# A change to a kernel

A Trainium2 kernel in Tile. Each change is traced through the code before it is run; then its result is given, and at the end why.

## The inputs

From the reference program:

~~~python
D_MODEL = 2048
BATCH = 1
SEQ = 256
DEPTH = 2
N_EVEN = (DEPTH + 1) // 2
N_ODD = DEPTH // 2
DN_ALPHA = (2.0 * DEPTH) ** 0.25
DN_BETA = (8.0 * DEPTH) ** -0.25
LN_EPS = 1e-5
CS_BLOCK = 128
POOL_WIDTH = D_MODEL // 2
POOL_WINDOWS = (2, 4, 8, 16)
POOL_GROUPS = len(POOL_WINDOWS)
POOL_GROUP_DIM = POOL_WIDTH // POOL_GROUPS
SB_HEADS = 8
SB_HEAD_DIM = (D_MODEL - POOL_WIDTH) // SB_HEADS
SB_WIDTH = SB_HEADS * SB_HEAD_DIM
SB_BLOCK = 128
EVEN_IN = POOL_WIDTH + 3 * SB_WIDTH
EVEN_MIX = POOL_WIDTH + SB_WIDTH
SGU_WIDTH = D_MODEL
SGU_GROUPS = 8
SGU_GROUP_DIM = SGU_WIDTH // SGU_GROUPS
SGU_CHUNK = 128
ODD_IN = 2 * SGU_WIDTH
FFN_DIM = 5632
N_EXPERTS = 8
TOP_K = 2
EXPERT_DIM = 1408
kernel_name = 'hybrid_pool_stickbreak_sgu_moe_deepnorm'
_first_inputs = setup_inputs
_narrow_inputs = setup_inputs
~~~

The reference program's inputs, by name, type and shape:

~~~text
x: float32 [1, 256, 2048]
even_w_in: float32 [1, 2048, 4096]
even_pool_w: float32 [1, 4, 256, 256]
even_pool_scale: float32 [1, 1024]
even_w_out: float32 [1, 2048, 2048]
even_ln1_g: float32 [1, 2048]
even_ln1_b: float32 [1, 2048]
even_ffn_w_gu: float32 [1, 2048, 11264]
even_ffn_w_down: float32 [1, 5632, 2048]
even_ln2_g: float32 [1, 2048]
even_ln2_b: float32 [1, 2048]
odd_w_in: float32 [1, 2048, 4096]
odd_sgu_ln_g: float32 [1, 2048]
odd_sgu_ln_b: float32 [1, 2048]
odd_sgu_w: float32 [1, 8, 128, 128]
odd_sgu_b: float32 [1, 8, 128]
odd_w_out: float32 [1, 2048, 2048]
odd_ln1_g: float32 [1, 2048]
odd_ln1_b: float32 [1, 2048]
odd_router: float32 [1, 2048, 8]
odd_moe_w_gu: float32 [1, 8, 2048, 2816]
odd_moe_w_down: float32 [1, 8, 1408, 2048]
odd_ln2_g: float32 [1, 2048]
odd_ln2_b: float32 [1, 2048]
~~~

## The kernel

This version passes the check below. Parts that the changes do not touch are left out, as marked.

~~~python
import math
from contextlib import ExitStack
import numpy as np
import concourse.bass as bass
import concourse.tile as tile
from concourse import mybir
F32 = mybir.dt.float32
F32R = mybir.dt.float32r
BF16 = mybir.dt.bfloat16
I32 = mybir.dt.int32
AF = mybir.ActivationFunctionType
ALU = mybir.AluOpType
AX = mybir.AxisListType
P = 128
D = 2048
KC = D // P
NT = 2
CB = 512
NCB = D // CB
WINDOWS = (2, 4, 8, 16)
NEXP = 8
FF_BLOCKS = 5632 // CB
EXP_W = (512, 512, 384)
EXP_KC = 1408 // P
# ... lines 25 to 28 left out
C_LT = 128
C_ONE = 256
# ... lines 31 to 49 left out
    pos = np.arange(2 * P)
    for g, w in enumerate(WINDOWS):
        cnt = np.minimum(pos + 1, w).astype(np.float32)
# ... lines 53 to 59 left out
class Trunk:
    def __init__(self, ctx, tc, i, out):
        self.ctx, self.tc, self.nc, self.i, self.out = ctx, tc, tc.nc, i, out
    def pool(self, name, bufs=1, side=None, space=None):
        kw = {} if space is None else {"space": space}
        return self.tc.tile_pool(name=name, bufs=bufs, side=side, **kw)
    def acc(self):
        return self.pacc.tile([P, CB], F32, tag="acc", name="acc")
    def ps(self):
# ... lines 69 to 87 stand in the diff
        mm(acc, xh, wl, start=False, stop=False)
        mm(acc, xl, wh, start=False, stop=last)
    def blocks(self, groups, lhs, tiles, w=CB):
        accs = {t: self.acc() for t in tiles}
        n = sum(g[2] for g in groups)
        k0 = 0
        for wh, wl, kc in groups:
            for t in tiles:
                for j in range(kc):
                    k = k0 + j
                    xh, xl = lhs(k, t)
                    self.mm3(accs[t][:, :w], xh, xl, wh[:, j, :], wl[:, j, :], k == 0, k == n - 1)
            k0 += kc
        return accs
    def block(self, groups, lhs, t, w=CB):
# ... lines 103 to 109 stand in the diff
            self.nc.tensor.transpose(ps[:, j * P:(j + 1) * P], src[:, j * P:(j + 1) * P], self.ident)
        return ps
# ... lines 112 to 120 stand in the diff
    def rstd(self, stats):
        nc, s = self.nc, self.psm
        mv = s.tile([P, 2], F32, tag="mv", name="mv", bufs=4)
        nc.vector.bn_aggr(mv, stats)
        v = s.tile([P, 1], F32, tag="lnv", name="lnv", bufs=4)
        y = s.tile([P, 1], F32, tag="lny", name="lny", bufs=4)
        q = s.tile([P, 1], F32, tag="lnq", name="lnq", bufs=4)
        nc.vector.tensor_scalar(v, mv[:, 1:2], EPS, None, ALU.add)
        nc.vector.tensor_scalar(y.bitcast(I32), v.bitcast(I32), -0.5, RSQRT_MAGIC, ALU.mult, ALU.add)
# ... lines 130 to 136 stand in the diff
        self.nc.vector.scalar_tensor_tensor(r, mean, -1.0, rstd, ALU.mult, ALU.mult)
        return r
    def ln_apply(self, x, mean, rstd, G, B, out=None):
        v = self.nc.vector
        v.scalar_tensor_tensor(x, x, mean, G, ALU.subtract, ALU.mult)
        v.scalar_tensor_tensor(x if out is None else out, x, rstd, B, ALU.mult, ALU.add)
    def add_stats(self, t, n, acc, stats, first):
        nc = self.nc
        hs = self.h[t][:, n * CB:(n + 1) * CB]
        if first:
            nc.vector.scalar_tensor_tensor(hs, hs, ALPHA, acc, ALU.mult, ALU.add)
        else:
            nc.vector.tensor_tensor(hs, hs, acc, ALU.add)
        if stats is not None:
            nc.vector.bn_stats(stats[:, n, :], hs)
# ... lines 152 to 157 stand in the diff
            xl = self.unit("xl")
            for q in range(2):
                n = half * 2 + q
                hs = self.h[t][:, n * CB:(n + 1) * CB]
                nc.vector.tensor_scalar(hs, hs, mean, rstd, ALU.subtract, ALU.mult)
                ps = self.transpose4(hs).rearrange("p (c t) -> p c t", c=4)
                f = self.pln.tile([P, 4, P], F32, tag="lnT", name="lnT")
                for j in range(4):
                    c = n * 4 + j
                    nc.scalar.activation(f[:, j, :], ps[:, j, :], AF.Identity, bias=bc[:, c:c + 1],
                                         scale=gc[:, c:c + 1])
                self.split_evac(f, xh[:, q * 4:q * 4 + 4, :], xl[:, q * 4:q * 4 + 4, :])
# ... lines 170 to 180 stand in the diff
            xh, xl = xT[t, k // 8]
            return xh[:, k % 8, :], xl[:, k % 8, :]
        return lhs
    def even_mixer(self):
        nc, i = self.nc, self.i
        xT = {}
        first = []
        def load_x(t, half):
            xh, xl = self.unit("x0h"), self.unit("x0l")
            raw = self.praw.tile([P, 8, P], F32, tag="raw", name="xraw")
            nc.sync.dma_start(raw, i["xT"][t, half].rearrange("p (k n) -> p k n", k=8))
            for q in range(2):
                qs = slice(q * 4, q * 4 + 4)
                self.split_evac(raw[:, qs, :], xh[:, qs, :], xl[:, qs, :])
            xT[t, half] = (xh, xl)
        for kg in range(4):
# ... lines 197 to 202 left out
        lhs = self.lhs_of(xT)
# ... lines 204 to 284 left out
    def pool_mixer(self, n, t):
        nc, pa = self.nc, self.pa
        mm = nc.tensor.matmul
# ... lines 288 to 291 left out
        hi, lo = self.mixP[t]
        for gl in range(2):
# ... lines 294 to 296 left out
            for c in range(2):
# ... lines 298 to 301 left out
                else:
                    mm(o, self.p[0][:, cs], self.band[:, bo + P:bo + 256], start=c == 0, stop=False,
                       skip_group_check=True)
                    mm(o, self.p[1][:, cs], self.band[:, bo + 256:bo + 384], start=False, stop=True,
                       skip_group_check=True)
# ... lines 307 to 309 left out
            for d in range(2):
                for c in range(2):
                    mm(y[:, d * P:(d + 1) * P], self.poolw[:, g, c, d * P:(d + 1) * P], dT[:, c, :],
                       start=d == 0 and c == 0, stop=c == 1, skip_group_check=True)
            for d in range(2):
                ch = g * 2 + d
                sc = self.pscale[:, ch:ch + 1]
                ys = y[:, d * P:(d + 1) * P]
# ... lines 318 to 332 stand in the diff
        lhs = self.lhs_of(xT)
        stats = [self.stats_tile() for _ in range(NT)]
        with self.pool("ffn", side="right") as pf:
            def gate_up(j):
                accs = {}
                hT = {}
                for u in range(2):
# ... lines 340 to 345 stand in the diff
            def down(j, hT, last):
                groups = [(*self.load_split(i["even_ffn_down"][j, n], 4, CB), 4) for n in range(NCB)]
                order = [(t, n) for t in range(NT) for n in range(NCB)] if last else \
                        [(t, n) for n in range(NCB) for t in range(NT)]
                G = B = None
                if last:
                    G, B = self.load_gb(i["even_ln2_g"], i["even_ln2_b"])
                for t, n in order:
                    acc = self.block([groups[n]], lambda k, t: (hT[t][0][:, k, :], hT[t][1][:, k, :]), t)
# ... lines 355 to 364 stand in the diff
            G, B = down(FF_BLOCKS - 1, prev, True)
        return stats, G, B
    def swiglu(self, pf, gate, up, w, nch, tag):
        nc = self.nc
        s = self.pln.tile([P, CB], F32, tag="lnT", name="silu")
        nc.scalar.activation(s[:, :w], gate[:, :w], AF.Silu)
        nc.vector.tensor_tensor(s[:, :w], s[:, :w], up[:, :w], ALU.mult)
        ps = self.transpose4(s, nch)
# ... lines 373 to 379 stand in the diff
        lhs = self.lhs_of(xT)
        mix = {}
        with self.pool("sgu", side="right") as pg:
            wT = pg.tile([P, 8, P], F32, tag="sguw", name="sguw", bufs=1)
            bB = pg.tile([P, 8, P], F32, tag="sgub", name="sgub", bufs=1)
# ... lines 385 to 390 stand in the diff
                groups = [(*self.load_split(i["odd_w_in"][n, kg], 4, CB), 4) for kg in range(4)]
                if n == 1:
                    nc.sync.dma_start(wT, i["odd_sgu_w"].rearrange("p (g t) -> p g t", g=8))
# ... lines 394 to 401 stand in the diff
                    acc = self.block(groups, lhs, t)
# ... lines 403 to 409 stand in the diff
                                vs = v[t, q // 2][:, (q % 2) * CB:(q % 2 + 1) * CB]
                                self.ln_apply(vs, mean, rstd, G[q], B[q])
                                ps = self.ps()
                                for j in range(4):
                                    c = q * 4 + j
                                    nc.tensor.matmul(ps[:, j * P:(j + 1) * P],
# ... lines 416 to 425 left out
                    else:
                        q = n - 4
                        u = pg.tile([P, CB], F32, tag="sguu", name="sguu", bufs=2)
                        nc.scalar.activation(u, acc, AF.Gelu_apprx_tanh)
                        ps = self.transpose4(u).rearrange("p (c t) -> p c t", c=4)
                        m = self.pln.tile([P, 4, P], F32, tag="lnT", name="sgum")
                        cs = slice((q % 2) * 4, (q % 2) * 4 + 4)
                        nc.vector.tensor_tensor(m, ps, mT[t, q // 2][:, cs, :], ALU.mult)
                        if q % 2 == 0:
                            mix[t, q // 2] = (self.unit("mxh"), self.unit("mxl"))
# ... lines 436 to 545 stand in the diff
        i8 = self.c[:, C_IOTA8:C_IOTA8 + NEXP]
        idx = small("idx", 1)
        ohs = []
        for r in range(2):
            if r == 0:
                vec.tensor_scalar(eq, logits, m8[:, 0:1], None, ALU.is_equal)
            else:
                vec.scalar_tensor_tensor(eq, logits, m8[:, 1:2], ohs[0], ALU.is_equal, ALU.is_gt)
            vec.tensor_tensor(eq, eq, i8, ALU.mult)
            vec.tensor_reduce(idx, eq, AX.X, ALU.min)
            oh = small(f"oh{r}")
            vec.tensor_scalar(oh, i8, idx, None, ALU.is_equal)
            ohs.append(oh)
        ex = small("ex", 1)
        w1 = small("w1", 1)
        w2 = small("w2", 1)
        vec.tensor_tensor(ex, m8[:, 1:2], m8[:, 0:1], ALU.subtract)
        nc.scalar.activation(ex, ex, AF.Exp)
        vec.tensor_scalar(w1, ex, 1.0, None, ALU.add)
        vec.reciprocal(w1, w1)
# ... lines 566 to 582 stand in the diff
                else:
# ... lines 584 to 605 stand in the diff
                   skip_group_check=True)
            DT = pm.tile([P, NT, P], F32R, tag="DT", name="DT", bufs=3)
            pv = ps.rearrange("p (a b) -> p a b", a=2)
            nc.scalar.copy(DT, pv[:, :, 0:P])
            gs = pm.tile([P, 1], F32, tag="gs", name="gs", bufs=4)
# ... lines 611 to 617 stand in the diff
        def lhs(k, t):
            ts = slice(p * P, (p + 1) * P)
            return xe[k // 4, 0][:, k % 4, ts], xe[k // 4, 1][:, k % 4, ts]
        hT = []
        for b, w in enumerate(EXP_W):
            accs = []
            for u in range(2):
                groups = []
                for kg in range(4):
                    if b < 2:
# ... lines 628 to 646 stand in the diff
            yl = pm.tile([P, CB], F32R, tag="yl", name="yl", bufs=1)
            nc.scalar.mul(yh, acc, gs)
            nc.vector.scalar_tensor_tensor(yl, acc, gs, yh.bitcast(F32), ALU.mult, ALU.subtract)
            for t in range(NT):
                ps = self.ps()
                nc.tensor.matmul(ps, DT[:, t, :], yh, start=True, stop=False)
                nc.tensor.matmul(ps, DT[:, t, :], yl, start=False, stop=True)
                self.add_stats(t, n, ps, None if stats is None else stats[t], first)
# ... lines 655 to 661 stand in the diff
        pc = e(self.pool("const"))
        self.psm = e(self.pool("small"))
        self.pln = e(self.pool("ln", 2))
        self.praw = e(self.pool("raw", 4))
        self.pw = e(self.pool("w", 4))
        self.punit = e(self.pool("units", 18))
# ... lines 668 to 673 stand in the diff
        nc.scalar.preload_act_table_set("natural_log_exp_and_others")
        mlhs = self.even_mixer()
        ph = e(self.pool("h", side="right"))
        self.h = [ph.tile([P, D], F32, tag=f"h{t}", name=f"h{t}") for t in range(NT)]
        for t in range(NT):
            nc.sync.dma_start(self.h[t], i["x"][t * P:(t + 1) * P, :])
        stats, G, B = self.out_proj(i["even_w_out"], mlhs, i["even_ln1_g"], i["even_ln1_b"])
        xT = {}
        for t in range(NT):
            self.ln_to_lhs(t, stats[t], 0, xT)
        stats, G, B = self.ffn(xT, G, B)
        xT = {}
# ... lines 686 to 693 stand in the diff
def pack_cols(w, cols, kgroups, width):
    kc = w.shape[0] // (P * kgroups)
    v = np.stack([w[:, c:c + width] for c in cols])
    v = v.reshape(len(cols), kgroups, kc, P, width)
    return np.ascontiguousarray(v.transpose(0, 1, 3, 2, 4)).reshape(len(cols), kgroups, P, kc * width)
def layouts(x, even_w_in, even_pool_w, even_pool_scale, even_w_out, even_ln1_g, even_ln1_b,
            even_ffn_w_gu, even_ffn_w_down, even_ln2_g, even_ln2_b,
# ... lines 701 to 709 left out
    cols = [3072, 3584, 1024, 2048, 1536, 2560, 0, 512]
# ... lines 711 to 716 left out
    for n, v in (("even_ln1_g", even_ln1_g), ("even_ln1_b", even_ln1_b), ("even_ln2_g", even_ln2_g),
                 ("even_ln2_b", even_ln2_b), ("odd_ln1_g", odd_ln1_g), ("odd_ln1_b", odd_ln1_b),
                 ("odd_ln2_g", odd_ln2_g), ("odd_ln2_b", odd_ln2_b),
                 ("odd_sgu_ln_g", odd_sgu_ln_g), ("odd_sgu_ln_b", odd_sgu_ln_b)):
        a[n] = np.ascontiguousarray(v[0])
    ff = FF_BLOCKS * CB
    cols = [c for j in range(FF_BLOCKS) for c in (j * CB, ff + j * CB)]
    a["even_ffn_gu"] = pack_cols(even_ffn_w_gu[0], cols, 4, CB).reshape(FF_BLOCKS, 2, 4, P, 4 * CB)
    wd = even_ffn_w_down[0].reshape(FF_BLOCKS, 4, P, NCB, CB)
# ... lines 726 to 732 stand in the diff
    a["odd_router"] = np.ascontiguousarray(
        odd_router[0].reshape(KC, P, NEXP).transpose(1, 0, 2)).reshape(P, KC * NEXP)
    ed = EXP_KC * P
    gu = odd_moe_w_gu[0]
# ... lines 737 to 743 stand in the diff
    nc = bacc.Bacc("TRN2", target_bir_lowering=False, num_devices=1, dynamic_dma_scratch_size=1024)
    i = {n: nc.dram_tensor(f"in_{n}_dram", s, F32, kind="ExternalInput").ap() for n, s in shapes.items()}
    out = nc.dram_tensor("out_0_dram", (NT * P, D), F32, kind="ExternalOutput").ap()
    with tile.TileContext(nc) as tc:
        trunk_kernel(tc, i, out)
# ... lines 749 to 755 left out
~~~

## The check

Each version is built for the chip and then run in the instruction-level simulator with its race detector on. The run must end, and the outputs must be finite and agree with the reference within bounds. A version can fail by a data race, a semaphore race, a deadlock, NaN or inf, wrong values, a read of memory that it has not written, or a refusal by the build. The simulator fills memory that was never written with NaN and refuses most reads of bytes that still belong to an earlier tile. Tile gives a tile its slot at its first write; tiles of one tag take their slots in the order in which the code first writes them, while other ready work may be reordered; a deadlock over slots is found when the kernel is built.

## Change 1, to the kernel above

~~~diff
--- before.py
+++ after.py
@@ -69,19 +69,32 @@
         return self.pps.tile([P, CB], F32, tag="ps", name="ps")
     def unit(self, name, dt=F32R, shape=None):
         return self.punit.tile(shape or [P, 8, P], dt, tag="unit", name=name)
-    def load_split(self, src, kc, w, parts=1):
+    def after(self, ins, fence):
+        if fence is not None:
+            self.tc.add_manual_dep(ins.ins, fence.ins.name, mybir.DependencyInfo(
+                mybir.DependencyClass.NoSync, mybir.DependencyReason.DATA), reason="order")
+    def load_raw(self, src, kc, w, parts=1, tiles=None):
+        src = src.rearrange("p (k n) -> p k n", k=kc)
+        if tiles is None:
+            raw = self.praw.tile([P, kc, w], F32, tag="raw", name="raw")
+            tiles = [raw[:, q:q + kc // parts, :] for q in range(0, kc, kc // parts)]
+        step = kc // len(tiles)
+        for q, r in enumerate(tiles):
+            self.nc.sync.dma_start(r, src[:, q * step:(q + 1) * step, :])
+        return tiles
+    def split(self, tiles, kc, w):
         nc = self.nc
-        raw = self.praw.tile([P, kc, w], F32, tag="raw", name="raw")
+        fence = self.fences.pop(0) if self.fences else None
         wh = self.pw.tile([P, kc, w], F32R, tag="wh", name="wh")
         wl = self.pw.tile([P, kc, w], F32R, tag="wl", name="wl")
-        src = src.rearrange("p (k n) -> p k n", k=kc)
-        step = kc // parts
-        for q in range(0, kc, step):
-            qs = slice(q, q + step)
-            nc.sync.dma_start(raw[:, qs, :], src[:, qs, :])
-            nc.scalar.copy(wh[:, qs, :], raw[:, qs, :])
-            nc.vector.tensor_tensor(wl[:, qs, :], raw[:, qs, :], wh[:, qs, :].bitcast(F32), ALU.subtract)
+        step = kc // len(tiles)
+        for q, raw in enumerate(tiles):
+            qs = slice(q * step, (q + 1) * step)
+            self.after(nc.scalar.copy(wh[:, qs, :], raw), fence)
+            self.after(nc.vector.tensor_tensor(wl[:, qs, :], raw, wh[:, qs, :].bitcast(F32), ALU.subtract), fence)
         return wh, wl
+    def load_split(self, src, kc, w, parts=1):
+        return self.split(self.load_raw(src, kc, w, parts), kc, w)
     def mm3(self, acc, xh, xl, wh, wl, first, last):
         mm = self.nc.tensor.matmul
         mm(acc, xh, wh, start=first, stop=False)
@@ -103,7 +116,7 @@
         return self.blocks(groups, lhs, [t], w)[t]
     def split_evac(self, src, hi, lo):
         self.nc.scalar.copy(hi, src)
-        self.nc.vector.tensor_tensor(lo, src, hi.bitcast(F32), ALU.subtract)
+        return self.nc.vector.tensor_tensor(lo, src, hi.bitcast(F32), ALU.subtract)
     def transpose4(self, src, n=4):
         ps = self.ps()
         for j in range(n):
@@ -112,9 +125,12 @@
     def load_gb(self, g, b):
         res = []
         for v in (g, b):
-            r = self.praw.tile([P, D], F32, tag="raw", name="gb")
-            self.nc.sync.dma_start(r, v.partition_broadcast(P))
-            res.append([r[:, n * CB:(n + 1) * CB] for n in range(NCB)])
+            cols = []
+            for half in range(2):
+                r = self.unit("gb", F32, [P, 1024])
+                self.nc.sync.dma_start(r, v[half * 1024:(half + 1) * 1024].partition_broadcast(P))
+                cols += [r[:, :CB], r[:, CB:]]
+            res.append(cols)
         return res
     def stats_tile(self):
         return self.psm.tile([P, NCB, 6], F32, tag="stats", name="stats", bufs=4)
@@ -130,7 +146,7 @@
         for _ in range(3):
             nc.vector.scalar_tensor_tensor(q, y, v, y, ALU.mult, ALU.mult)
             nc.vector.tensor_scalar(q, q, -0.5, 1.5, ALU.mult, ALU.add)
-            nc.vector.tensor_tensor(y, y, q, ALU.mult)
+            self.last = nc.vector.tensor_tensor(y, y, q, ALU.mult)
         return mv[:, 0:1], y
     def nmr(self, mean, rstd):
         r = self.psm.tile([P, 1], F32, tag="nmr", name="nmr", bufs=4)
@@ -152,6 +168,7 @@
     def ln_to_lhs(self, t, stats, which, xT):
         nc = self.nc
         mean, rstd = self.rstd(stats)
+        self.fences += [self.last] * (1 if t == 0 else 7)
         gc, bc = self.lncols[:, 2 * which, :], self.lncols[:, 2 * which + 1, :]
         for half in range(2):
             xh = self.unit("xh")
@@ -170,11 +187,15 @@
             xT[t, half] = (xh, xl)
     def finish_h(self, G, B):
         v = self.nc.vector
-        for t in range(NT):
-            for n in range(NCB):
-                hs = self.h[t][:, n * CB:(n + 1) * CB]
-                v.tensor_tensor(hs, hs, G[n], ALU.mult)
-                v.tensor_tensor(hs, hs, B[n], ALU.add)
+        def piece(t, n, fence):
+            hs = self.h[t][:, n * CB:(n + 1) * CB]
+            self.after(v.tensor_tensor(hs, hs, G[n], ALU.mult), fence)
+            v.tensor_tensor(hs, hs, B[n], ALU.add)
+        self.todo = [(t, n, piece) for n in range(NCB) for t in range(NT)]
+    def flush(self, fence, k=2):
+        for _ in range(min(k, len(self.todo))):
+            t, n, piece = self.todo.pop(0)
+            piece(t, n, fence)
     @staticmethod
     def lhs_of(xT):
         def lhs(k, t):
@@ -318,15 +339,22 @@
                 nc.scalar.mul(hi[:, ch, :], ys, sc)
                 nc.vector.scalar_tensor_tensor(lo[:, ch, :], ys, sc, hi[:, ch, :].bitcast(F32),
                                                ALU.mult, ALU.subtract)
-    def out_proj(self, w, lhs, g, b):
+    def out_proj(self, w, lhs, g, b, router=None):
         stats = [self.stats_tile() for _ in range(NT)]
         for n in range(NCB):
             groups = [(*self.load_split(w[n, kg], 4, CB), 4) for kg in range(4)]
             if n == NCB - 1:
                 G, B = self.load_gb(g, b)
+                if router is not None:
+                    self.load_ahead()
             for t in range(NT):
                 acc = self.block(groups, lhs, t)
                 self.add_stats(t, n, acc, stats[t], True)
+                if router is not None:
+                    if n > 0:
+                        router(t, n - 1)
+                    if n == NCB - 1:
+                        router(t, n)
         return stats, G, B
     def ffn(self, xT, G, B):
         nc, i = self.nc, self.i
@@ -340,6 +368,8 @@
                     groups = [(*self.load_split(i["even_ffn_gu"][j, u, kg], 4, CB), 4) for kg in range(4)]
                     for t in range(NT):
                         accs[u, t] = self.block(groups, lhs, t)
+                        if j == 1 or (j == 0 and u == 1):
+                            self.flush(self.lo_ins)
                         if u == 1:
                             hT[t] = self.swiglu(pf, accs[0, t], accs[1, t], CB, 4, "f")
                 return hT
@@ -355,10 +385,10 @@
                     self.add_stats(t, n, acc, stats[t] if last else None, j == 0)
                 return G, B
             prev = None
+            self.finish_h(G, B)
+            self.lo_ins = None
             for j in range(FF_BLOCKS):
                 hT = gate_up(j)
-                if j == 0:
-                    self.finish_h(G, B)
                 if prev is not None:
                     down(j - 1, prev, False)
                 prev = hT
@@ -373,7 +403,7 @@
         hi = pf.tile([P, 4, P], F32R, tag="hTh", name="hTh", bufs=4)
         lo = pf.tile([P, 4, P], F32R, tag="hTl", name="hTl", bufs=4)
         pv = ps[:, :w].rearrange("p (c t) -> p c t", c=nch)
-        self.split_evac(pv, hi[:, :nch, :], lo[:, :nch, :])
+        self.lo_ins = self.split_evac(pv, hi[:, :nch, :], lo[:, :nch, :])
         return hi, lo
     def sgu(self, xT, G0, B0):
         nc, i = self.nc, self.i
@@ -385,6 +415,7 @@
             v = {(t, hf): pg.tile([P, 1024], F32, tag="sguv", name="sguv", bufs=4)
                  for t in range(NT) for hf in range(2)}
             mT = {}
+            self.finish_h(G0, B0)
             stats = [self.stats_tile() for _ in range(NT)]
             G = B = None
             for n in range(8):
@@ -394,8 +425,6 @@
                     nc.sync.dma_start(bB.rearrange("p g t -> p (g t)"), i["odd_sgu_b"].partition_broadcast(P))
                     nc.gpsimd.affine_select(wT, wT, pattern=[[0, 8], [1, P]], compare_op=ALU.is_ge, fill=0.0,
                                             base=0, channel_multiplier=-1)
-                if n == 1:
-                    self.finish_h(G0, B0)
                 if n == 3:
                     G, B = self.load_gb(i["odd_sgu_ln_g"], i["odd_sgu_ln_b"])
                 for t in range(NT):
@@ -403,7 +432,9 @@
                     if n < 4:
                         vs = v[t, n // 2][:, (n % 2) * CB:(n % 2 + 1) * CB]
                         nc.scalar.activation(vs, acc, AF.Gelu_apprx_tanh)
-                        nc.vector.bn_stats(stats[t][:, n, :], vs)
+                        bs = nc.vector.bn_stats(stats[t][:, n, :], vs)
+                        if n in (1, 2):
+                            self.flush(bs)
                         if n == 3:
                             mean, rstd = self.rstd(stats[t])
                             for q in range(4):
@@ -436,110 +467,150 @@
                         hi, lo = mix[t, q // 2]
                         self.split_evac(m, hi[:, cs, :], lo[:, cs, :])
         return self.lhs_of(mix)
-    def moe(self, stats, G, B):
+    def router_prep(self, pm):
+        nc, i = self.nc, self.i
+        self.gR = pm.tile([P, KC, NEXP], F32, tag="gR", name="gR", bufs=1)
+        bR = pm.tile([P, KC, NEXP], F32, tag="bR", name="bR", bufs=1)
+        cols = pm.tile([P, 2, KC], F32, tag="rcols", name="rcols", bufs=1)
+        red = pm.tile([P, 2 * NEXP], F32, tag="rred", name="rred", bufs=1)
+        self.rows = pm.tile([P, 2 * NEXP], F32, tag="rrows", name="rrows", bufs=1)
+        nc.sync.dma_start(bR, i["odd_router"].rearrange("p (k e) -> p k e", k=KC))
+        nc.sync.dma_start(cols, i["ln_cols"][:, 4 * KC:].rearrange("p (a c) -> p a c", a=2))
+        for a, dst in ((0, self.gR), (1, bR)):
+            nc.vector.tensor_tensor(dst, bR, cols[:, a, :].unsqueeze(2).to_broadcast([P, KC, NEXP]), ALU.mult)
+            nc.vector.tensor_reduce(red[:, a * NEXP:(a + 1) * NEXP], dst.rearrange("p k e -> p e k"), AX.X, ALU.add)
+        ps = self.ps()
+        nc.tensor.matmul(ps[:, :2 * NEXP], self.c[:, C_ONE:C_ONE + P], red, start=True, stop=True)
+        nc.vector.tensor_copy(self.rows, ps[:, :2 * NEXP])
+        self.lg = self.acc()
+    def router_step(self, t, n):
+        nc = self.nc
+        ps = self.transpose4(self.h[t][:, n * CB:(n + 1) * CB])
+        rT = self.pln.tile([P, CB], F32, tag="lnT", name="rT")
+        nc.scalar.copy(rT, ps)
+        for j in range(4):
+            k = n * 4 + j
+            nc.tensor.matmul(self.lg[:, t * NEXP:(t + 1) * NEXP], rT[:, j * P:(j + 1) * P], self.gR[:, k, :],
+                             start=k == 0 and t == 0, stop=k == KC - 1, skip_group_check=True)
+    def load_ahead(self):
+        self.ahead = []
+        for u in range(2):
+            for kg in range(4):
+                n = u * 4 + kg
+                tiles = None
+                if 4 <= n < 7:
+                    tiles = [self.unit("ahead", F32, [P, 2, CB]) for _ in range(2)]
+                elif n == 7:
+                    tiles = [self.pm.tile([P, 4, P], F32, tag="hTh", name="ahead", bufs=4).rearrange(
+                        "p a b -> p (a b)").unsqueeze(1) for _ in range(4)]
+                self.ahead.append(self.load_raw(self.i["odd_moe_gu"][0, u, kg], 4, CB, tiles=tiles))
+        tiles = [self.pm.tile([P, 4, P], F32, tag="hTl", name="ahead", bufs=4).rearrange(
+            "p a b -> p (a b)").unsqueeze(1) for _ in range(4)]
+        self.ahead.append(self.load_raw(self.i["odd_moe_gu"][0, 2, 0], 4, CB, tiles=tiles))
+    def moe(self, pm, stats, G, B):
         nc, tc, i = self.nc, self.tc, self.i
-        with self.pool("moe", side="right") as pm:
-            self.pm = pm
-            router = pm.tile([P, KC, NEXP], F32, tag="router", name="router", bufs=1)
-            nc.sync.dma_start(router, i["odd_router"].rearrange("p (k e) -> p k e", k=KC))
-            xtok = {}
-            sel, pos1, gg = {}, {}, {}
+        xtok = {}
+        sel, pos1, gg = {}, {}, {}
+        mm = nc.tensor.matmul
+        for t in range(NT):
+            gg[t] = pm.tile([P, 2 * P], F32R, tag="gg", name="gg", bufs=2)
+            nc.vector.tensor_copy(gg[t][:, :P], self.ident)
+            nc.gpsimd.memset(gg[t][:, P:].bitcast(F32), 0.0)
+        for t in range(NT):
+            mean, rstd = self.rstd(stats[t])
+            if t == 0:
+                self.fences += [self.last]
+            nmr = self.nmr(mean, rstd)
+            lrow = pm.tile([P, NEXP], F32, tag="lrow", name="lrow", bufs=2)
+            logits = pm.tile([P, NEXP], F32, tag="logits", name="logits", bufs=2)
+            nc.vector.scalar_tensor_tensor(lrow, self.rows[:, :NEXP], nmr, self.rows[:, NEXP:],
+                                           ALU.mult, ALU.add)
+            nc.vector.scalar_tensor_tensor(logits, self.lg[:, t * NEXP:(t + 1) * NEXP], rstd, lrow,
+                                           ALU.mult, ALU.add)
+            sel[t], gates = self.top2(logits)
+            if t == 1:
+                self.fences += [self.last] * 3
+            gv = gg[t][:, P:P + 2 * NEXP].rearrange("p (e s) -> p e s", s=2)
+            nc.scalar.copy(gv[:, :, 0], gates)
+            nc.vector.tensor_tensor(gv[:, :, 1], gates, gv[:, :, 0].bitcast(F32), ALU.subtract)
+            pp = self.ps()
+            mm(pp[:, :NEXP], self.c[:, C_LT:C_LT + P], sel[t], start=True, stop=t == 0)
+            if t == 1:
+                mm(pp[:, :NEXP], self.c[:, C_ONE:C_ONE + P], sel[0], start=False, stop=True)
+            pos1[t] = pm.tile([P, NEXP], F32, tag="pos1", name="pos1", bufs=2)
+            nc.vector.scalar_tensor_tensor(pos1[t], pp[:, :NEXP], 1.0, sel[t], ALU.add, ALU.mult)
+            for half in range(2):
+                xtok[t, half] = (self.unit("xth", shape=[P, 1024]), self.unit("xtl", shape=[P, 1024]))
+            for n in range(NCB):
+                hs = self.h[t][:, n * CB:(n + 1) * CB]
+                if t:
+                    nc.scalar.activation(hs, hs, AF.Identity, bias=nmr, scale=rstd)
+                    nc.vector.tensor_tensor(hs, hs, G[n], ALU.mult)
+                    nc.vector.tensor_tensor(hs, hs, B[n], ALU.add)
+                else:
+                    self.ln_apply(hs, mean, rstd, G[n], B[n])
+                xh, xl = xtok[t, n // 2]
+                cs = slice((n % 2) * CB, (n % 2 + 1) * CB)
+                nc.scalar.copy(xh[:, cs], hs)
+                nc.gpsimd.tensor_tensor(xl[:, cs], hs, xh[:, cs].bitcast(F32), ALU.subtract)
+        cnt = self.ps()
+        mm(cnt[:, :NEXP], self.c[:, C_ONE:C_ONE + P], sel[0], start=True, stop=False)
+        mm(cnt[:, :NEXP], self.c[:, C_ONE:C_ONE + P], sel[1], start=False, stop=True)
+        most = pm.tile([P, 1], I32, tag="most", name="most", bufs=1)
+        nc.vector.tensor_reduce(most, cnt[:, :NEXP], AX.X, ALU.max)
+        fstats = [self.stats_tile() for _ in range(NT)]
+        gat = self.gather(xtok, [pos1[t][:, 0:2] for t in range(NT)], gg, 0, 0)
+        for q in range(4):
+            gat[3](q)
+        for e in range(NEXP):
+            cur = gat
+            hT = self.expert_up(e, cur, e % 2)
+            step = None
+            if e % 2 and e + 1 < NEXP:
+                gat = self.gather(xtok, [pos1[t][:, e + 1:e + 3] for t in range(NT)], gg, e + 1, 0)
+                step = gat[3]
+            self.expert_down(e, cur, e % 2, hT, e == 0, fstats if e == NEXP - 1 else None, step)
+        G, B = self.load_gb(i["odd_ln2_g"], i["odd_ln2_b"])
+        most_v = nc.values_load(most[0:1, 0:1], min_val=0, max_val=2 * P)
+        with tc.If(most_v > P):
+            pr = pm.tile([P, NT, NEXP], F32, tag="pr", name="pr", bufs=1)
             for t in range(NT):
-                gg[t] = pm.tile([P, 2 * P], F32R, tag="gg", name="gg", bufs=2)
-                nc.vector.tensor_copy(gg[t][:, :P], self.ident)
-                nc.gpsimd.memset(gg[t][:, P:].bitcast(F32), 0.0)
+                nc.vector.tensor_copy(pr[:, t, :], pos1[t])
+            with tc.For_i(0, NEXP) as e:
+                gat = self.gather(xtok, [pr[:, t, 0:1] for t in range(NT)], gg, 0, P, num=1)
+                for q in range(4):
+                    gat[3](q)
+                hT = self.expert_up(e, gat, 0)
+                self.expert_down(e, gat, 0, hT, False, None)
+                sh = pm.tile([P, NT, 3 * NEXP], F32, tag="sh", name="sh", bufs=1)
+                for t in range(NT):
+                    gv = gg[t][:, P:P + 2 * NEXP]
+                    nc.vector.tensor_copy(sh[:, t, :NEXP], pr[:, t, :])
+                    nc.vector.tensor_copy(sh[:, t, NEXP:], gv.bitcast(F32))
+                    nc.vector.tensor_copy(pr[:, t, 0:NEXP - 1], sh[:, t, 1:NEXP])
+                    nc.vector.tensor_copy(gv[:, 0:2 * NEXP - 2], sh[:, t, NEXP + 2:3 * NEXP])
             for t in range(NT):
-                mean, rstd = self.rstd(stats[t])
-                nmr = self.nmr(mean, rstd) if t else None
-                lg = self.acc()
-                for half in range(2):
-                    xtok[t, half] = (self.unit("xth", shape=[P, 1024]), self.unit("xtl", shape=[P, 1024]))
                 for n in range(NCB):
-                    hs = self.h[t][:, n * CB:(n + 1) * CB]
-                    if t:
-                        nc.scalar.activation(hs, hs, AF.Identity, bias=nmr, scale=rstd)
-                        nc.vector.tensor_tensor(hs, hs, G[n], ALU.mult)
-                        nc.vector.tensor_tensor(hs, hs, B[n], ALU.add)
-                    else:
-                        self.ln_apply(hs, mean, rstd, G[n], B[n])
-                    ps = self.transpose4(hs)
-                    rT = self.pln.tile([P, CB], F32, tag="lnT", name="rT")
-                    nc.scalar.copy(rT, ps)
-                    for j in range(4):
-                        k = n * 4 + j
-                        nc.tensor.matmul(lg[:, :NEXP], rT[:, j * P:(j + 1) * P], router[:, k, :],
-                                         start=k == 0, stop=k == KC - 1)
-                    xh, xl = xtok[t, n // 2]
-                    cs = slice((n % 2) * CB, (n % 2 + 1) * CB)
-                    nc.scalar.copy(xh[:, cs], hs)
-                    eng = nc.gpsimd if t and n < 3 else nc.vector
-                    eng.tensor_tensor(xl[:, cs], hs, xh[:, cs].bitcast(F32), ALU.subtract)
-                sel[t], gates = self.top2(lg)
-                gv = gg[t][:, P:P + 2 * NEXP].rearrange("p (e s) -> p e s", s=2)
-                nc.scalar.copy(gv[:, :, 0], gates)
-                nc.vector.tensor_tensor(gv[:, :, 1], gates, gv[:, :, 0].bitcast(F32), ALU.subtract)
-                pp = self.ps()
-                mm = nc.tensor.matmul
-                mm(pp[:, :NEXP], self.c[:, C_LT:C_LT + P], sel[t], start=True, stop=t == 0)
-                if t == 1:
-                    mm(pp[:, :NEXP], self.c[:, C_ONE:C_ONE + P], sel[0], start=False, stop=True)
-                pos1[t] = pm.tile([P, NEXP], F32, tag="pos1", name="pos1", bufs=2)
-                nc.vector.scalar_tensor_tensor(pos1[t], pp[:, :NEXP], 1.0, sel[t], ALU.add, ALU.mult)
-            cnt = self.ps()
-            mm(cnt[:, :NEXP], self.c[:, C_ONE:C_ONE + P], sel[0], start=True, stop=False)
-            mm(cnt[:, :NEXP], self.c[:, C_ONE:C_ONE + P], sel[1], start=False, stop=True)
-            most = pm.tile([P, 1], I32, tag="most", name="most", bufs=1)
-            nc.vector.tensor_reduce(most, cnt[:, :NEXP], AX.X, ALU.max)
-            fstats = [self.stats_tile() for _ in range(NT)]
-            gat = self.gather(xtok, [pos1[t][:, 0:2] for t in range(NT)], gg, 0, 0)
-            for e in range(NEXP):
-                cur = gat
-                hT = self.expert_up(e, cur, e % 2)
-                if e % 2 and e + 1 < NEXP:
-                    gat = self.gather(xtok, [pos1[t][:, e + 1:e + 3] for t in range(NT)], gg, e + 1, 0)
-                self.expert_down(e, cur, e % 2, hT, e == 0, fstats if e == NEXP - 1 else None)
-            most_v = nc.values_load(most[0:1, 0:1], min_val=0, max_val=2 * P)
-            with tc.If(most_v > P):
-                pr = pm.tile([P, NT, NEXP], F32, tag="pr", name="pr", bufs=1)
-                for t in range(NT):
-                    nc.vector.tensor_copy(pr[:, t, :], pos1[t])
-                with tc.For_i(0, NEXP, 2) as e:
-                    gat = self.gather(xtok, [pr[:, t, 0:2] for t in range(NT)], gg, 0, P)
-                    for p in range(2):
-                        hT = self.expert_up(e + p, gat, p)
-                        self.expert_down(e + p, gat, p, hT, False, None)
-                    sh = pm.tile([P, NT, 3 * NEXP], F32, tag="sh", name="sh", bufs=1)
-                    for t in range(NT):
-                        gv = gg[t][:, P:P + 2 * NEXP]
-                        nc.vector.tensor_copy(sh[:, t, :NEXP], pr[:, t, :])
-                        nc.vector.tensor_copy(sh[:, t, NEXP:], gv.bitcast(F32))
-                        nc.vector.tensor_copy(pr[:, t, 0:NEXP - 2], sh[:, t, 2:NEXP])
-                        nc.vector.tensor_copy(gv[:, 0:2 * NEXP - 4], sh[:, t, NEXP + 4:3 * NEXP])
-                for t in range(NT):
-                    for n in range(NCB):
-                        nc.vector.bn_stats(fstats[t][:, n, :], self.h[t][:, n * CB:(n + 1) * CB])
-            G, B = self.load_gb(i["odd_ln2_g"], i["odd_ln2_b"])
-            k = 0
-            for t in range(NT):
-                mean, rstd = self.rstd(fstats[t])
-                nmr = self.nmr(mean, rstd)
-                for n in range(NCB):
-                    hs = self.h[t][:, n * CB:(n + 1) * CB]
-                    if k % 3 == 2:
-                        self.ln_apply(hs, mean, rstd, G[n], B[n])
-                    else:
-                        nc.scalar.activation(hs, hs, AF.Identity, bias=nmr, scale=rstd)
-                        nc.vector.tensor_tensor(hs, hs, G[n], ALU.mult)
-                        nc.gpsimd.tensor_tensor(hs, hs, B[n], ALU.add)
-                    nc.sync.dma_start(self.out[t * P:(t + 1) * P, n * CB:(n + 1) * CB], hs)
-                    k += 1
-    def top2(self, lg):
+                    nc.vector.bn_stats(fstats[t][:, n, :], self.h[t][:, n * CB:(n + 1) * CB])
+        k = 0
+        for t in range(NT):
+            mean, rstd = self.rstd(fstats[t])
+            nmr = self.nmr(mean, rstd)
+            for n in range(NCB):
+                hs = self.h[t][:, n * CB:(n + 1) * CB]
+                if k % 3 == 2:
+                    self.ln_apply(hs, mean, rstd, G[n], B[n])
+                else:
+                    nc.scalar.activation(hs, hs, AF.Identity, bias=nmr, scale=rstd)
+                    nc.vector.tensor_tensor(hs, hs, G[n], ALU.mult)
+                    nc.gpsimd.tensor_tensor(hs, hs, B[n], ALU.add)
+                nc.sync.dma_start(self.out[t * P:(t + 1) * P, n * CB:(n + 1) * CB], hs)
+                k += 1
+    def top2(self, logits):
         nc, s = self.nc, self.pm
         vec = nc.vector
         def small(tag, w=NEXP):
             return s.tile([P, w], F32, tag=tag, name=tag, bufs=2)
-        logits = small("logits")
-        vec.tensor_copy(logits, lg[:, :NEXP])
         m8 = small("m8")
         vec.max(m8, logits)
         eq = small("eq")
@@ -566,17 +637,17 @@
         vec.tensor_tensor(w2, ex, w1, ALU.mult)
         sel = small("sel")
         gates = small("gates")
-        vec.tensor_tensor(sel, ohs[0], ohs[1], ALU.add)
+        self.last = vec.tensor_tensor(sel, ohs[0], ohs[1], ALU.add)
         vec.tensor_scalar(gates, ohs[0], w1, None, ALU.mult)
         vec.scalar_tensor_tensor(gates, ohs[1], w2, gates, ALU.mult, ALU.add)
         return sel, gates
-    def gather(self, xtok, pos, gg, e, offset):
+    def gather(self, xtok, pos, gg, e, offset, num=2):
         nc, pm = self.nc, self.pm
         mm = nc.tensor.matmul
         Dt = []
         for t in range(NT):
-            d = pm.tile([P, 2, P], F32R, tag="Dt", name="Dt", bufs=2)
-            for p in range(2):
+            d = pm.tile([P, 2, P], F32R, tag="Dt", name="Dt", bufs=2)[:, :num, :]
+            for p in range(num):
                 if offset:
                     nc.vector.tensor_scalar(d[:, p, :], self.iota1, float(offset), pos[t][:, p:p + 1],
                                             ALU.add, ALU.is_equal)
@@ -584,22 +655,26 @@
                     nc.vector.tensor_scalar(d[:, p, :], self.iota1, pos[t][:, p:p + 1], None, ALU.is_equal)
             Dt.append(d)
         xe = {}
-        for q in range(4):
+        us = {}
+        def quarter(q):
             for part in range(2):
-                u = self.unit("xe", shape=[P, 4, 2 * P])
+                if q % (3 - num) == 0:
+                    us[part] = self.unit("xe", shape=[P, (3 - num) * 4, num * P])
+                u = us[part][:, q % (3 - num) * 4:q % (3 - num) * 4 + 4, :]
                 for r in range(2):
                     ps = self.ps()
                     for j in range(2):
-                        o = ps[:, j * 256:(j + 1) * 256]
+                        o = ps[:, j * num * P:(j + 1) * num * P]
                         c = q * 4 + r * 2 + j
                         cs = slice((c % 8) * P, (c % 8 + 1) * P)
                         for t in range(NT):
                             mm(o, xtok[t, c // 8][part][:, cs], Dt[t].rearrange("p a b -> p (a b)"),
                                start=j == 0 and t == 0, stop=t == 1, skip_group_check=True)
-                    nc.scalar.copy(u[:, r * 2:r * 2 + 2, :], ps.rearrange("p (c t) -> p c t", c=2))
+                    nc.scalar.copy(u[:, r * 2:r * 2 + 2, :],
+                                   ps[:, :2 * num * P].rearrange("p (c t) -> p c t", c=2))
                 xe[q, part] = u
         DTs, gss = [], []
-        for p in range(2):
+        for p in range(num):
             ps = self.ps()
             for t in range(NT):
                 mm(ps[:, t * 256:(t + 1) * 256], Dt[t][:, p, :], gg[t], start=t == 0, stop=True,
@@ -611,7 +686,7 @@
             nc.vector.tensor_reduce(gs, pv[:, :, P + 2 * (e + p):P + 2 * (e + p) + 2], AX.XY, ALU.add)
             DTs.append(DT)
             gss.append(gs)
-        return xe, DTs, gss
+        return xe, DTs, gss, quarter
     def expert_up(self, e, gat, p):
         i, pm = self.i, self.pm
         xe = gat[0]
@@ -628,19 +703,23 @@
                         src = i["odd_moe_gu"][e, b * 2 + u, kg]
                     else:
                         src = i["odd_moe_gu2"][e, u, kg]
-                    groups.append((*self.load_split(src, 4, w), 4))
+                    raw = self.ahead.pop(0) if self.ahead else self.load_raw(src, 4, w)
+                    groups.append((*self.split(raw, 4, w), 4))
                 accs.append(self.block(groups, lhs, 0, w))
             hT.append(self.swiglu(pm, accs[0], accs[1], w, w // P, "m"))
         return hT
-    def expert_down(self, e, gat, p, hT, first, stats):
+    def expert_down(self, e, gat, p, hT, first, stats, step=None):
         nc, i, pm = self.nc, self.i, self.pm
         DT, gs = gat[1][p], gat[2][p]
         def lhs(k, t):
             return hT[k // 4][0][:, k % 4, :], hT[k // 4][1][:, k % 4, :]
         for n in range(NCB):
+            if step is not None:
+                step(n)
             groups = []
             for kg, kc in enumerate((4, 4, 3)):
-                src = i["odd_moe_down"][e, n][:, kg * 4 * CB:kg * 4 * CB + kc * CB]
+                o = kg * 4 * CB * P
+                src = i["odd_moe_down"][e, n][o:o + kc * CB * P].rearrange("(p m) -> p m", p=P)
                 groups.append((*self.load_split(src, kc, CB), kc))
             acc = self.block(groups, lhs, 0)
             yh = pm.tile([P, CB], F32R, tag="yh", name="yh", bufs=2)
@@ -655,7 +734,7 @@
     def load_consts(self):
         nc, i = self.nc, self.i
         nc.sync.dma_start(self.c, i["consts"][:, 0:C_MAIN])
-        nc.sync.dma_start(self.lncols, i["ln_cols"].rearrange("p (a c) -> p a c", a=4))
+        nc.sync.dma_start(self.lncols, i["ln_cols"][:, :4 * KC].rearrange("p (a c) -> p a c", a=4))
     def build(self):
         nc, ctx, i = self.nc, self.ctx, self.i
         e = ctx.enter_context
@@ -668,6 +747,7 @@
         self.pacc = e(self.pool("acc", 4, space=bass.MemoryType.PSUM))
         self.pps = e(self.pool("ps", 4, space=bass.MemoryType.PSUM))
         self.c = pc.tile([P, C_MAIN], F32, tag="c", name="c")
+        self.fences = []
         self.lncols = pc.tile([P, 4, KC], F32, tag="lncols", name="lncols")
         self.ident = self.c[:, C_IDENT:C_IDENT + P]
         self.iota1 = self.c[:, C_IOTA1:C_IOTA1 + P]
@@ -686,8 +766,11 @@
         for t in range(NT):
             self.ln_to_lhs(t, stats[t], 1, xT)
         mlhs = self.sgu(xT, G, B)
-        stats, G, B = self.out_proj(i["odd_w_out"], mlhs, i["odd_ln1_g"], i["odd_ln1_b"])
-        self.moe(stats, G, B)
+        pm = e(self.pool("moe", side="right"))
+        self.pm = pm
+        self.router_prep(pm)
+        stats, G, B = self.out_proj(i["odd_w_out"], mlhs, i["odd_ln1_g"], i["odd_ln1_b"], self.router_step)
+        self.moe(pm, stats, G, B)
 def trunk_kernel(tc, i, out):
     with ExitStack() as ctx:
         Trunk(ctx, tc, i, out).build()
@@ -726,7 +809,8 @@
     a["even_ffn_down"] = np.ascontiguousarray(wd.transpose(0, 3, 2, 1, 4)).reshape(FF_BLOCKS, NCB, P, 4 * CB)
     a["odd_w_in"] = pack_cols(odd_w_in[0], [2048, 2560, 3072, 3584, 0, 512, 1024, 1536], 4, CB)
     a["ln_cols"] = np.ascontiguousarray(np.stack(
-        [v[0].reshape(KC, P).T for v in (even_ln1_g, even_ln1_b, even_ln2_g, even_ln2_b)], axis=1)).reshape(P, 4 * KC)
+        [v[0].reshape(KC, P).T for v in (even_ln1_g, even_ln1_b, even_ln2_g, even_ln2_b, odd_ln1_g, odd_ln1_b)],
+        axis=1)).reshape(P, 6 * KC)
     a["odd_sgu_w"] = np.ascontiguousarray(odd_sgu_w[0].transpose(2, 0, 1)).reshape(P, 8 * P)
     a["odd_sgu_b"] = np.ascontiguousarray(odd_sgu_b[0].reshape(8 * P))
     a["odd_w_out"] = pack_cols(odd_w_out[0], range(0, D, CB), 4, CB)
@@ -737,7 +821,9 @@
     a["odd_moe_gu"] = np.stack([pack_cols(gu[x], [0, ed, CB, ed + CB], 4, CB) for x in range(NEXP)])
     a["odd_moe_gu2"] = np.stack([pack_cols(gu[x], [2 * CB, ed + 2 * CB], 4, EXP_W[2]) for x in range(NEXP)])
     wd = odd_moe_w_down[0].reshape(NEXP, EXP_KC, P, NCB, CB)
-    a["odd_moe_down"] = np.ascontiguousarray(wd.transpose(0, 3, 2, 1, 4)).reshape(NEXP, NCB, P, EXP_KC * CB)
+    a["odd_moe_down"] = np.concatenate(
+        [np.ascontiguousarray(wd[:, k:k + kc].transpose(0, 3, 2, 1, 4)).reshape(NEXP, NCB, P * kc * CB)
+         for k, kc in ((0, 4), (4, 4), (8, 3))], axis=2)
     return a
 def build_nc(shapes):
     import concourse.bacc as bacc
~~~

### Trace

1. The hunks, in order.
- `after`, `load_raw`, `split`: the weight load is cut in two, and NoSync fences are added; tags `raw`, `wh`, `wl`.
- `split_evac`, `rstd`, `swiglu`, `top2`: record an instruction handle.
- `load_gb`: G and B move from `raw` (2 slots) to `unit` (4 slots of 18).
- `ln_to_lhs`: pushes 1 or 7 fences.
- `finish_h`/`flush`: 8 deferred pieces on `h`.
- `out_proj`: calls `load_ahead` and `router`.
- `ffn`, `sgu`: flush points.
- `router_prep`, `router_step`: new small tiles; `self.lg` holds an `acc` bank.
- `load_ahead`: 9 early loads into `raw`, `unit`, `hTh`, `hTl`.
- `moe`: logits formed from `lg`; `load_gb` moves before the `If`; the loop uses `num=1`.
- `gather`, `expert_up`, `expert_down`: `quarter` steps; flat down weights.
- `load_consts`, `build`, `layouts`: `ln_cols` 6*KC wide; the `moe` pool opens earlier.

2. Fences. Can one point backwards? Each fence instruction is traced before the `split` that pops it. Even `ln_to_lhs` pushes 8, popped by the 8 loads of `gate_up(0)`; the second pushes 8 for `sgu` n=0,1; `moe` pushes 4 for the first four splits of expert 0.
At j=0, u=0, splits 1 to 3 wait for `rstd` of t=1, which needs only `stats[1]` and small tags with bufs=4. No cycle forms.
The argument order `after(ins, fence)` is `add_manual_dep(ins.ins, fence.ins.name, ...)`. Read as "`ins` depends on `fence`" it is safe; a reversed reading would put `bn_stats` behind an `h` piece, or `rstd` behind the splits. The Trainium skill does not say.

3. Flush counts. `ffn`: j=0,u=1 gives 2 calls and j=1 gives 4, 2 pieces each: capacity 12 for 8 pieces. All are traced before `down(0)`, which follows `gate_up(1)`. The first call has `self.lo_ins = None`, which `after` skips. `sgu`: n in (1,2) times 2 tiles times 2 is exactly 8. Both lists empty before `h` is next added to.

4. Router algebra. Logits equal `rstd*(h@gR) + nmr*colsum(gR) + colsum(bR)`. For a=0 `gR = bR*g` is traced before a=1 overwrites `bR` in place, and `cols` rows 0,1 are `odd_ln1_g`, `odd_ln1_b`. The ones matmul broadcasts both column sums into `rows`. `router(t, n-1)` reads `h` columns after their `add_stats`, and n=3 also runs `router(t, 3)`, so k covers 0 to 15.

5. Is `lg` accumulated correctly? The trace order is (0,0), (1,0), (0,1), (1,1), (0,2), (0,3), (1,2), (1,3). The Trainium skill, PSUM — Partial Sum Buffer, allows two groups in a bank when only the first matmul issued has `first_mm` and the columns are disjoint. `start=k == 0 and t == 0` does that; t=1 uses columns 8:16, whose bits are clear, so it overwrites. Both write one tile, and matmuls complete in program order. `lg` pins one of four `acc` banks, while `out_proj` needs one at a time.

6. `raw` slots under `load_ahead`. Ahead 0 to 3 take all four `raw` slots once the n=3 splits of `out_proj` release them, and hold them until the splits in `expert_up(0)`. No `raw` tile is traced between, as G and B now sit in `unit`. Those splits need `wh` slots, freed when `out_proj` ends. `hTh` and `hTl` ahead tiles (four each, bufs=4) are popped as entries 7 and 8. The `swiglu` of b=0 writes a real `hTh` after entry 7 is split. It also writes a real `hTl`, whose four slots hold entry 8, split at b=1,u=0,kg=0, traced later. That split needs only a `wh` slot, freed by the b=0 matmuls, and does not depend on the `swiglu`. Tile may reorder it, so this delays but does not block. Entry 8 is `[0, 2, 0]`, matching `b*2+u = 2`.

7. `unit` slots at odd `out_proj` n=3: `mix` 8, gb 4, ahead 6, total 18 of 18. `mix` then frees 8, which `xtok` takes: 4+6+8 = 18. G and B are freed after the t=1 normalisation, leaving 14.

8. The first gather allocates `xe`: with num=2, `q % 1 == 0` always, so 4 quarters times 2 parts give 8 units of [P,4,256]. With `xtok` 8 and ahead 6 live, 4 slots are free: q=0 and q=1 fit, and q=2 needs further slots.

9. Can slots be freed for q=2 and q=3? `xtok` stays live until the `If` loop. `xe` q=0,1 are read by all six blocks of `expert_up(0)`, and by expert 1. The six ahead units are entries 4,5,6, split at b=0,u=1,kg=0..2. Each split needs a `wh`/`wl` slot, bufs=4, first written in code order after the four of u=0.
The u=0 block runs k=0..15, with group kg reading `xe[k // 4]`. Group 0 needs only `xe[0]`, group 1 only `xe[1]`. Their matmuls can run, which releases `wh` slots 0 and 1. Entry 4 splits and frees 2 units, entry 5 frees 2 more. These four slots take `xe` q=2 and q=3. The cycle does not close under a scheduler that reorders ready work; the count is exact, 8+8+2 = 18.

10. Later gathers. `step(n)` allocates the next `xe` during `expert_down` of an odd expert, after `expert_up` has read the old `xe` for the last time: 8+8 = 16. `DT` has bufs=3: the new gather's second `DT` waits for DT[0] or DT[1] of the old pair; DT[0] was released after the even expert, so new 0 takes the third slot and new 1 the freed one. `gs` has 4 for 4. `Dt` slots are free once the former quarters have run.

11. The `If`. Live units are `xtok` 8 and gb 4. With num=1, `q % 2 == 0` allocates [P,8,128] at q=0,2 for two parts, 4 units: 16. `o` spans 128 columns, the copy reads `ps[:, :256]`, all written. The shifts move one expert: `pr` by 1, `gv` by 2, reading `sh[10:24]`, 14 wide onto 14. `self.ahead` and `self.fences` are empty by then.

12. Other phases for `unit`. `ffn`: `xT` 8 plus gb 4, then 4 more at the last `down`. `sgu`: `xT` 8, G0/B0 4 freed at n=2, new gb 4; the allocation of `mT` is in lines left out. If it used units, 4 more, then `mix` grows to 8 after gb is released: 8+4+8 would exceed 18 only if `mT` halves outlived their quarters, a count the change does not alter.

13. Down weights: groups are concatenated at offsets 0, 4·CB·P, 8·CB·P, equal to `kg*4*CB*P`. The GpSimd subtract has SBUF operands only. SBUF growth in `moe` is about 1 KiB; the total cannot be formed.

14. Weighing. No certain fault is found. The riskiest place is the `unit` and `hTl` occupancy of steps 6 to 9, closed by `xe[k // 4]` letting groups 0 and 1 release `wh` slots early; a build deadlock is the remaining risk. The forecast is a pass.

Verdict before the run: it passes the check (chance of passing: 66 in 100).

### Result

The version passed the check.

## Why change 1 passed

A near version deadlocked:

~~~text
DeadlockException: Deadlock detected!
Tile raw_15271 (needed by I-15131, BassTileConditionalBlock from kernel.py::549) is waiting for a slot of tag 'raw' (without tag= or offset=, a tile's tag is its name) of pool 'raw' (bufs=4); only 2 of that tag's slots are held (by gb_15113, gb_15115), but this control-flow block can't start until as many are free as its body uses.
If the tiles on a line above must be live at the same time, raise bufs= for their tag or give some of them another tag.
  line 808, in kernel: nc = build_nc({n: v.shape for n, v in a.items()})
  line 802, in build_nc: with tile.TileContext(nc) as tc:
~~~

From that version to this one (the hunks that bear on the fault; 8 others are left out):

~~~diff
--- before.py
+++ after.py
@@ -119,7 +126,10 @@
         res = []
         for v in (g, b):
-            r = self.praw.tile([P, D], F32, tag="raw", name="gb")
-            self.nc.sync.dma_start(r, v.partition_broadcast(P))
-            res.append([r[:, n * CB:(n + 1) * CB] for n in range(NCB)])
+            cols = []
+            for half in range(2):
+                r = self.unit("gb", F32, [P, 1024])
+                self.nc.sync.dma_start(r, v[half * 1024:(half + 1) * 1024].partition_broadcast(P))
+                cols += [r[:, :CB], r[:, CB:]]
+            res.append(cols)
         return res
     def stats_tile(self):
@@ -551,11 +577,10 @@
             for t in range(NT):
                 nc.vector.tensor_copy(pr[:, t, :], pos1[t])
-            with tc.For_i(0, NEXP, 2) as e:
-                gat = self.gather(xtok, [pr[:, t, 0:2] for t in range(NT)], gg, 0, P)
+            with tc.For_i(0, NEXP) as e:
+                gat = self.gather(xtok, [pr[:, t, 0:1] for t in range(NT)], gg, 0, P, num=1)
                 for q in range(4):
                     gat[3](q)
-                for p in range(2):
-                    hT = self.expert_up(e + p, gat, p)
-                    self.expert_down(e + p, gat, p, hT, False, None)
+                hT = self.expert_up(e, gat, 0)
+                self.expert_down(e, gat, 0, hT, False, None)
                 sh = pm.tile([P, NT, 3 * NEXP], F32, tag="sh", name="sh", bufs=1)
                 for t in range(NT):
@@ -631,11 +656,14 @@
             Dt.append(d)
         xe = {}
+        us = {}
         def quarter(q):
             for part in range(2):
-                u = self.unit("xe", shape=[P, 4, 2 * P])
+                if q % (3 - num) == 0:
+                    us[part] = self.unit("xe", shape=[P, (3 - num) * 4, num * P])
+                u = us[part][:, q % (3 - num) * 4:q % (3 - num) * 4 + 4, :]
                 for r in range(2):
                     ps = self.ps()
                     for j in range(2):
-                        o = ps[:, j * 256:(j + 1) * 256]
+                        o = ps[:, j * num * P:(j + 1) * num * P]
                         c = q * 4 + r * 2 + j
                         cs = slice((c % 8) * P, (c % 8 + 1) * P)
~~~

The place where the near version failed is the entry to `tc.If(most_v > P)`. The change moves `load_gb(i["odd_ln2_g"], i["odd_ln2_b"])` above that block, so G and B stay live across it.

The deciding rule comes from the message: a control-flow block cannot start until as many slots of a tag are free as the further slots its body takes.

In the near version `load_gb` still took `self.praw.tile([P, D], F32, tag="raw", name="gb")`. Two of the four `raw` slots were held (`gb_15113`, `gb_15115`), their readers stand after the block, and the body's weight loads wanted more than the two left. The build gave no program. In the original kernel the same line was safe because the load stood after the `If`.

Here `self.unit("gb", F32, [P, 1024])` leaves all four `raw` slots free and moves the load to `unit`: `xtok` 8 plus `gb` 4 hold 12 of 18, and 6 are free. With `num=1`, `q % (3 - num) == 0` holds at q=0 and q=2, for two parts, so the body takes 4. With `num=2` it would take 8, which would likely be refused under the same rule (not run).

The simulator pass settles nothing about the chip.

The trace in hindsight. The forecast was right. Step 11 came nearest to the deciding place, counting 8+4+4 = 16 of 18 units at the `If`. It never counted `raw` there, nor stated the entry rule; step 1 only noted the move of `load_gb`, and step 6 counted `raw` only under `load_ahead`.

The fence count of step 2 holds, 1+7 = 8 for the 8 loads of `gate_up(0)`.

The pass settles the doubts of steps 6 and 9: no slot deadlock over `hTl` or `unit`. Step 12 rested on left-out `mT` lines, step 2 on a guess at `add_manual_dep`, step 13 on an unformed total.

To carry over. When a change moves a tile's load above a Tile `If` and its readers stay below, count for each tag the slots held at entry against the further slots the body takes; the block starts only when that many are free.
